# A change to a kernel

A Trainium2 kernel in Tile. Each change is traced through the code before it is run; then its result is given, and at the end why.

## The inputs

From the reference program:

~~~python
D_MODEL = 1024
BATCH = 1
SEQ = 256
DEPTH = 1
MEM_LEN = 256
POOL_WIDTH = D_MODEL // 2
POOL_WINDOWS = (2, 4, 8, 16)
POOL_GROUP = POOL_WIDTH // len(POOL_WINDOWS)
ATTN_WIDTH = D_MODEL - POOL_WIDTH
ATTN_HEAD_DIM = 64
ATTN_HEADS = ATTN_WIDTH // ATTN_HEAD_DIM
IN_WIDTH = POOL_WIDTH + 3 * ATTN_WIDTH
MOBA_BLOCK = 256
MOBA_TOPK = 3
Q_CHUNK = 16
XATTN_HEADS = 4
XATTN_HEAD_DIM = D_MODEL // XATTN_HEADS
D_FF = -(-8 * D_MODEL // (3 * 256)) * 256
DEEPNORM_ALPHA = (2.0 * DEPTH) ** 0.25
DEEPNORM_BETA = (8.0 * DEPTH) ** -0.25
LN_EPS = 1e-5
kernel_name = "hymba_pool_moba_deepnorm_layer"
_drawn_inputs = setup_inputs
def setup_inputs(seed: int = 0) -> dict:
    key = jax.random.key(seed)
    ks = jax.random.split(key, 20)
    f32 = jnp.float32
    nrm = lambda k, shape, s: jax.random.normal(k, shape, f32) * s
    L, D = DEPTH, D_MODEL
    return {
        "x": nrm(ks[0], (BATCH, SEQ, D), 1.0),
        "mem": nrm(ks[1], (BATCH, MEM_LEN, D), 1.0),
        "w_in": nrm(ks[2], (L, D, IN_WIDTH), D ** -0.5),
        "w_pool": nrm(ks[3], (L, len(POOL_WINDOWS), POOL_GROUP, POOL_GROUP), POOL_GROUP ** -0.5),
        "pool_scale": 1.0 + nrm(ks[4], (L, POOL_WIDTH), 0.02),
        "w_out": nrm(ks[5], (L, D, D), D ** -0.5 * DEEPNORM_BETA),
        "ln1_g": 1.0 + nrm(ks[6], (L, D), 0.02),
        "ln1_b": nrm(ks[7], (L, D), 0.02),
        "w_xq": nrm(ks[8], (L, D, D), D ** -0.5),
        "w_xkv": nrm(ks[9], (L, D, 2 * D), D ** -0.5),
        "w_xo": nrm(ks[10], (L, D, D), D ** -0.5 * DEEPNORM_BETA),
        "ln2_g": 1.0 + nrm(ks[11], (L, D), 0.02),
        "ln2_b": nrm(ks[12], (L, D), 0.02),
        "w_gate": nrm(ks[13], (L, D, D_FF), D ** -0.5),
        "w_up": nrm(ks[14], (L, D, D_FF), D ** -0.5),
        "w_down": nrm(ks[15], (L, D_FF, D), D_FF ** -0.5 * DEEPNORM_BETA),
        "ln3_g": 1.0 + nrm(ks[16], (L, D), 0.02),
        "ln3_b": nrm(ks[17], (L, D), 0.02),
    }
def setup_inputs(seed=0):
    import zlib
    import numpy as np
    out = dict(_drawn_inputs(seed))
    spreads = {}
    factors = {'pool_scale': 8.0,
     'ln1_b': 2.761,
     'ln2_g': 2.728,
     'ln2_b': 2.769,
     'ln3_g': 2.861,
     'ln3_b': 2.874}
    for name, (base, spread) in spreads.items():
        noise = np.random.default_rng([zlib.crc32(name.encode()), seed]).standard_normal(out[name].shape)
        drawn = base * np.exp(spread * noise) if base else spread * noise
        out[name] = __import__('jax').numpy.asarray(drawn.astype(out[name].dtype))
    for name, factor in factors.items():
        out[name] = (out[name] * factor).astype(out[name].dtype)
    return out
~~~

## The kernel

This version passes the check below.

~~~python
from contextlib import ExitStack
import concourse.bass as bass
import concourse.tile as tile
from concourse import mybir
from concourse.masks import make_identity
from concourse._compat import with_exitstack
F32 = mybir.dt.float32
F32R = mybir.dt.float32r
AF = mybir.ActivationFunctionType
OP = mybir.AluOpType
AX = mybir.AxisListType
P = 128
D = 1024
S = 256
T = S // P
KD = D // P
CW = 256
HD = 64
XH = 4
DFF = 2816
FB = DFF // P
NFC = DFF // CW
WINDOWS = (2, 4, 8, 16)
PADW = 16
ALPHA = 2.0 ** 0.25
EPS = 1e-5
NEG = -3.0e38
RAW_BUFS, W_BUFS, AHEAD = 7, 9, 9
A8_BUFS = 9
PR_BUFS = 6
BUSY = 9
SEVEN, LAG, LATE = 9, 2, 4
def r32(t):
    return t.bitcast(F32)
class Stream:
    def __init__(self, nc, pool):
        self.nc, self.pool = nc, pool
        self.src, self.raws, self.tiles, self.homes = [], [], [], []
        self.loads, self.splits = {}, {}
        self.used, self.held = 0, True
        self.pace, self.asked = 1, 0
        self.cuts = {}
        self.items, self.freed, self.rest = [], 0, {}
        self.kept = set()
    def add(self, src, parts=2):
        n = src.shape[1] // parts
        first = len(self.items)
        for i in range(parts):
            self.items.append(("whole", len(self.src)))
            self.src.append(src[:, i * n:(i + 1) * n, :])
        return range(first, len(self.items))
    def add_sums(self, rows, home):
        first, r = len(self.items), len(self.src)
        self.src += rows
        self.items += [("sums", r), ("made", r)]
        self.rest[r] = home or (lambda: self.raws[r + 1][:, :, :D // 2])
        self.kept.add(r) if home is None else None
        return [[first], [first + 1]]
    def add_home(self, home):
        self.items.append(("home", home))
        return [len(self.items) - 1]
    def part(self, i):
        return [self.pool.tile([P, 1, D], F32R, tag=tag, name=f"w{i}{tag[0]}") for tag in ("hi", "lo")]
    def sums(self, i, r):
        nc, H = self.nc, D // 2
        (xh, xl), (yh, yl) = x, y = self.part(i), self.part(i + 1)
        up, down = self.raws[r], self.raws[r + 1]
        left, right = slice(0, H), slice(H, D)
        b11, b12, b21, b22 = [w[:, :, s] for w in (up, down) for s in (left, right)]
        nc.scalar.copy(xh[:, :, left], b11)
        nc.vector.tensor_sub(xl[:, :, left], b11, r32(xh[:, :, left]))
        nc.vector.tensor_sub(b11, b12, b11)
        nc.vector.tensor_sub(b12, b22, b12)
        nc.scalar.copy(yh, up)
        nc.vector.tensor_sub(b22, b22, b11)
        nc.vector.tensor_sub(self.rest[r](), b21, b22)
        nc.scalar.copy(xh[:, :, right], b22)
        nc.vector.tensor_sub(yl, up, r32(yh))
        nc.vector.tensor_sub(xl[:, :, right], b22, r32(xh[:, :, right]))
        return [x, y]
    def before(self, number, load):
        self.loads.setdefault(number, []).append(load)
    def before_split(self, number, split):
        self.splits.setdefault(number, []).append(split)
    def fetch(self, upto, queue):
        while len(self.raws) < min(upto, len(self.src)):
            i = len(self.raws)
            for load in self.loads.pop(i, []):
                load()
            src = self.src[i]
            if i < len(self.homes):
                raw = self.homes[i]
            else:
                raw = self.pool.tile(list(src.shape), F32, tag="raw", name=f"w{i}r", bufs=RAW_BUFS)
            for n, s in enumerate(self.parts(i)):
                (queue[n] if isinstance(queue, tuple) else queue).dma_start(raw[:, :, s], src[:, :, s])
            self.raws.append(raw)
    def parts(self, i):
        return self.cuts.get(i, [slice(0, self.src[i].shape[2])])
    def prepare(self, upto, now=False):
        nc = self.nc
        while len(self.tiles) < min(upto, len(self.items)):
            i = len(self.tiles)
            kind, r = self.items[i]
            if kind == "sums" and upto < i + 2 and not now:
                break
            for split in self.splits.pop(i, []):
                split()
            if kind == "whole":
                self.fetch(r + 1, nc.sync)
                raw = self.raws[r]
                hi = self.pool.tile(list(raw.shape), F32R, tag="hi", name=f"w{i}h")
                lo = self.pool.tile(list(raw.shape), F32R, tag="lo", name=f"w{i}l")
                for s in self.parts(r):
                    nc.scalar.copy(hi[:, :, s], raw[:, :, s])
                nc.vector.tensor_sub(lo, raw, r32(hi))
                self.tiles.append((hi, lo))
                self.freed = r + 1
            elif kind == "sums":
                self.fetch(r + 2, nc.sync)
                self.tiles += self.sums(i, r)
                self.freed = r + (1 if r in self.kept else 2)
            else:
                raw, (hi, lo) = r(), self.part(i)
                self.freed += len(self.kept)
                self.kept.clear()
                s = slice(0, raw.shape[2])
                nc.scalar.copy(hi[:, :, s], raw)
                nc.vector.tensor_sub(lo[:, :, s], raw, r32(hi[:, :, s]))
                self.tiles.append((hi, lo))
            self.fetch(max(self.freed, len(self.homes)) + RAW_BUFS, nc.sync)
    def next(self):
        i = len(self.tiles)
        return i + (2 if i < len(self.items) and self.items[i][0] == "sums" else 1)
    def count(self, number):
        kind, r = self.items[number]
        return self.src[r].shape[1] if kind == "whole" else 1
    def get(self, numbers, k):
        n = self.count(numbers[0])
        self.prepare(numbers[k // n] + 1, True)
        self.asked += 1
        if not self.held and self.asked % self.pace == 0:
            self.prepare(min(self.used + AHEAD, self.next()))
        hi, lo = self.tiles[numbers[k // n]]
        return hi[:, k % n, :], lo[:, k % n, :]
    def rows(self, numbers):
        return sum(self.count(i) for i in numbers)
    def done(self, numbers, k):
        n = self.count(numbers[0])
        if k % n == n - 1:
            self.used += 1
@with_exitstack
def decoder_layer(
    ctx: ExitStack, tc: tile.TileContext, x, x_t, mem_t, w_qkv, w_u, w_pool, pool_scale, w_out,
    ln1_g, ln1_b, w_xq, w_xk, w_xkv, w_xo, ln2_g, ln2_b, w_gu, w_down, ln3_g, ln3_b, out,
):
    nc = tc.nc
    cp = ctx.enter_context(tc.tile_pool(name="const", bufs=1))
    wp = ctx.enter_context(tc.tile_pool(name="weights", bufs=W_BUFS))
    ap = ctx.enter_context(tc.tile_pool(name="acts", bufs=A8_BUFS))
    sp = ctx.enter_context(tc.tile_pool(name="small", bufs=3))
    pa = ctx.enter_context(tc.tile_pool(name="pacc", bufs=4, space=bass.MemoryType.PSUM))
    pb = ctx.enter_context(tc.tile_pool(name="pmisc", bufs=4, space=bass.MemoryType.PSUM))
    hp = ctx.enter_context(tc.tile_pool(name="hop", bufs=3, space=bass.MemoryType.DRAM))
    ctx.enter_context(tc.manual_schedule())
    early = ctx.enter_context(ExitStack())
    ep = early.enter_context(tc.tile_pool(name="early", bufs=1))
    def a8(name, dt=F32):
        return ap.tile([P, KD, S], dt, tag="a8", name=name)
    def bank(name):
        return pb.tile([P, 512], F32, tag="b", name=name)
    def accbank(name):
        return pa.tile([P, 512], F32, tag="acc", name=name)
    ws = Stream(nc, wp)
    def cols(w, c):
        return ws.add(w[c])
    def rows(w, k0, c0, nk=1, width=D):
        return ws.add(w[k0 * P:(k0 + nk) * P, c0:c0 + width].rearrange("(k p) n -> p k n", p=P), 1)
    def block(w, at, shape):
        j, n = shape
        return w[at:at + P * j * n].rearrange("(p j n) -> p j n", p=P, j=j)
    c_qk = []
    for k in range(KD):
        if k < 3:
            first = [ws.add(block(w_qkv, (2 * k + j) * P * 512, (1, 512)), 1)[0] for j in range(2)]
            c_qk.append(range(first[0], first[1] + 1))
        else:
            c_qk.append(ws.add(block(w_qkv, k * P * 1024, (2, 512)), 1))
    c_v = [ws.add(block(w_qkv, (KD + i) * P * 1024, (2, 512)), 1) for i in range(KD // 2)]
    ws.cuts[0] = [slice(0, 128), slice(128, 256), slice(256, 512)]
    c_u = [cols(w_u, c) for c in range(2)]
    c_xk = [cols(w_xk, c) for c in range(4)]
    c_mix = [rows(w_out, k, 0) for k in range(KD)]
    c_xv = [rows(w_xkv, k, D) for k in range(KD)]
    c_xq = [cols(w_xq, c) for c in range(4)]
    c_xo = [rows(w_xo, k, 0) for k in range(KD)]
    def row(k):
        return w_down[k * P:(k + 1) * P].rearrange("(k p) n -> p k n", p=P)
    t4 = {}
    def t4_home(c):
        if c // 2 not in t4:
            tag, bufs = (("r", 2), ("r", 2), ("g", None), ("b", None))[c // 2]
            t4[c // 2] = nmp.tile([P, 1, D], F32, name=f"t4{c // 2}", tag=tag, **({"bufs": bufs} if bufs else {}))
        return t4[c // 2][:, :, c % 2 * 512:(c % 2 + 1) * 512]
    c_gu, c_sums = [], []
    for c in range(NFC):
        c_gu.append(ws.add(w_gu[c], 4))
        n = c - LAG
        if 0 <= n < SEVEN:
            c_sums.append(ws.add_sums([row(2 * n), row(2 * n + 1)], (lambda n=n: t4_home(n)) if n < SEVEN - 1 else None))
    c_t4, c_low = {}, {}
    c_t4[SEVEN - 1] = ws.add_home(lambda: ws.rest[ws.items[c_sums[-1][0][0]][1]]())
    c_low[SEVEN - 1] = ws.add(row(2 * SEVEN - 1), 1)
    for n in range(0, SEVEN - 1, 2):
        home = lambda n=n: t4[n // 2]
        if n < LATE:
            c_t4[n] = ws.add_home(home)
        for c in (n, n + 1):
            c_low[c] = ws.add(row(2 * c + 1), 1)
        if n >= LATE:
            c_t4[n] = ws.add_home(home)
    c_dn = {c: [ws.add(row(2 * c + f), 1) for f in range(2)] for c in range(SEVEN, NFC)}
    xt = ap.tile([P, T, D], F32, tag="a8", name="xt")
    xT = (a8("xTh", F32R), a8("xTl", F32R))
    mT = (a8("mTh", F32R), a8("mTl", F32R))
    def load_x():
        nc.sync.dma_start(xt, x.rearrange("(t p) d -> p t d", p=P))
    xr = a8("xr")
    home = [ap.tile([P, 4, 512], F32, tag="a8", name=f"wr{i}") for i in range(2)]
    ws.homes = [home[0][:, n:n + 1, :] for n in range(4)]
    ws.homes += [home[1][:, 0:1, :], home[1][:, 1:2, :], home[1][:, 2:4, :]]
    def load_xt(k, n=2):
        nc.sync.dma_start(xr[:, k:k + n, :], block(x_t, k * P * S, (n, S)))
    def split_xt(k, n=2):
        split(xT[0][:, k:k + n, :], xT[1][:, k:k + n, :], xr[:, k:k + n, :])
    mr = []
    def load_mem():
        mr.append(a8("mr"))
        nc.sync.dma_start(mr[0], mem_t)
    def split_mem(k):
        split(mT[0][:, k:k + 4, :], mT[1][:, k:k + 4, :], mr[0][:, k:k + 4, :])
    wpl = ep.tile([P, 4, P], F32, name="wpl")
    psc = ep.tile([P, 4], F32, name="psc")
    def load_pool():
        nc.sync.dma_start(wpl, w_pool)
        nc.sync.dma_start(psc, pool_scale)
    gb = {}
    def load_norm(tag, i, v):
        def load():
            gb[tag, i] = nmp.tile([P, D], F32, tag=tag, name=f"{tag}{i}")
            nc.sync.dma_start(gb[tag, i], v[None, :].to_broadcast([P, D]))
        return load
    ws.before(c_v[3][0], load_mem)
    ws.before(c_xk[1][0], load_pool)
    ws.before(c_mix[3][0], load_x)
    ws.before(c_gu[1][1], load_norm("g", 2, ln2_g))
    ws.before(c_gu[1][2], load_norm("b", 2, ln2_b))
    ident = cp.tile([P, P], F32, name="ident")
    make_identity(nc, ident)
    tri = ep.tile([P, S], F32, name="tri")
    nc.gpsimd.memset(tri, 0.0)
    nc.gpsimd.affine_select(
        out=tri[:, P:], in_=tri[:, P:], compare_op=OP.is_ge, fill=NEG, base=0,
        pattern=[[-1, P]], channel_multiplier=1,
    )
    cnt = ep.tile([P, PADW], F32, name="cnt")
    nc.gpsimd.iota(cnt, pattern=[[1, PADW]], base=1, channel_multiplier=0,
                   allow_small_or_imprecise_dtypes=True)
    mhalf = cp.tile([P, 96], F32, name="mhalf")[:, :1]
    nc.gpsimd.memset(mhalf, -0.5)
    upad = ep.tile([P, 4, PADW + S], F32, name="upad")
    nc.gpsimd.memset(upad[:, :, :PADW], 0.0)
    fac = ep.tile([P, 4, PADW], F32, name="fac")
    def three(ps, w, y, start, stop, part=False):
        (wa, wb), (ya, yb) = w, y
        nc.tensor.matmul(ps, wa, ya, start=start, stop=False, skip_group_check=part)
        nc.tensor.matmul(ps, wa, yb, start=False, stop=False, skip_group_check=part)
        nc.tensor.matmul(ps, wb, ya, start=False, stop=stop, skip_group_check=part)
    def pair(hl, *ix):
        return hl[0][ix], hl[1][ix]
    ALL = slice(None)
    def proj_t(pss, numbers, yT):
        for k in range(KD):
            hi, lo = ws.get(numbers, k)
            y_hi, y_lo = pair(yT, ALL, k)
            for f in range(2):
                s = slice(f * P, (f + 1) * P)
                for n, (w, y) in enumerate(((hi, y_hi), (hi, y_lo), (lo, y_hi))):
                    nc.tensor.matmul(pss[f], w[:, s], y, start=k == 0 and f == 0 and n == 0,
                                     stop=k == KD - 1 and n == 2, skip_group_check=True)
                if f == 1:
                    ws.done(numbers, k)
                yield
    def proj_n(pss, numbers, yT, last=True):
        for k in range(KD):
            for t, ps in pss.items():
                three(ps, pair(yT, ALL, k, slice(t * P, (t + 1) * P)), ws.get(numbers, k), k == 0, k == KD - 1)
            if last:
                ws.done(numbers, k)
            yield
    def proj_rows(acc, chunks, get, pieces, first, last, free, again=False):
        last_k = sum(ws.rows(numbers) for numbers in chunks) - 1
        k0 = 0
        for numbers in chunks:
            nk = ws.rows(numbers)
            for t in sorted({piece[0] for piece in pieces}):
                for j in range(nk):
                    k = k0 + j
                    y = pair(get(k), ALL, slice(t * P, (t + 1) * P))
                    hi, lo = ws.get(numbers, j)
                    for piece in pieces:
                        if piece[0] == t:
                            s = slice(*piece[1:])
                            three(acc[piece], y, (hi[:, s], lo[:, s]), first and k == 0, last and k == last_k,
                                  again)
                    if free and t == pieces[-1][0]:
                        ws.done(numbers, j)
                    yield
            k0 += nk
    def run(gen, n=None):
        while n is None or n > 0:
            if next(gen, gen) is gen:
                return False
            n = None if n is None else n - 1
        return True
    def split(h, l, ps):
        nc.scalar.copy(h, ps)
        nc.vector.tensor_sub(l, ps, r32(h))
    def split_scaled(h, l, ps, scale):
        nc.scalar.mul(h, ps, scale)
        nc.vector.scalar_tensor_tensor(l, ps, scale, r32(h), op0=OP.mult, op1=OP.subtract)
    def transpose_tok(dst, tok, t, k0):
        ps = bank("tp")
        for k in range(4):
            nc.tensor.transpose(ps[:, k * P:(k + 1) * P], tok[:, (k0 + k) * P:(k0 + k + 1) * P], ident)
        ts = slice(t * P, (t + 1) * P)
        split(dst[0][:, k0:k0 + 4, ts], dst[1][:, k0:k0 + 4, ts], ps.rearrange("p (k t) -> p k t", k=4))
    def turned(blocks, n, name, queue=nc.sync):
        st = sp.tile([P, 4, n, 32], F32, name=f"{name}s", tag="pair", bufs=3)
        for at, src in blocks:
            m = src.shape[1]
            nc.vector.transpose(st[:, :, at:at + m, :].rearrange("p j m b -> p m j b"),
                                src.rearrange("p m (j b) -> p m j b", b=32))
        via = hp.tile([P, 4, n * 32], F32, name=f"{name}d")
        queue.dma_start(via, st.rearrange("p j m b -> p j (m b)"))
        return via
    def landed(via, n, name, queue=nc.sync, raw=None):
        if raw is None:
            raw = sp.tile([P, 4, n, 32], F32, name=f"{name}r", tag="pair", bufs=3)
        for j in range(4):
            queue.dma_start(raw[32 * j:32 * (j + 1)].rearrange("p i m b -> p i (m b)"),
                              via[:, j, :].rearrange("(i a) r -> a i r", i=4))
        return raw
    qkT = a8("qkT")
    qT, kT = qkT[:, 0:4, :], qkT[:, 4:8, :]
    def keep_busy(n):
        ps = bank("busy")
        spark = nc.const_aps.tensor(0.0, [P, P], F32)
        for _ in range(n):
            nc.tensor.matmul(ps[:, :P], spark, spark, start=True, stop=True)
    qk = [accbank(f"pqk{i}").rearrange("p (f t) -> p f t", f=2) for i in range(4)]
    def keep_qk(i):
        dst = qkT[:, 2 * i:2 * i + 2, :]
        if i == 0:
            nc.scalar.mul(dst, qk[i], HD ** -0.5)
        elif i == 1:
            nc.vector.tensor_scalar(dst, qk[i], HD ** -0.5, None, op0=OP.mult)
        elif i == 2:
            nc.scalar.copy(dst, qk[i])
        else:
            nc.vector.tensor_copy(dst, qk[i])
    def product_qk(k):
        x_hi, x_lo = pair(xT, ALL, k)
        for j in range(2):
            hi, lo = ws.get(c_qk[k], j)
            halves = (2 * j, 2 * j + 1)
            order = [(i, f, hi, y) for i in halves for f in range(2) for y in (x_hi, x_lo)]
            if k == j == 0:
                order = [(i, f, hi, y) for i in halves for y in (x_hi, x_lo) for f in range(2)]
            order += [(i, f, lo, x_hi) for i in halves for f in range(2)]
            for i, f, w, y in order:
                c = 2 * (i % 2) + f
                nc.tensor.matmul(qk[i][:, f, :], w[:, c * P:(c + 1) * P], y,
                                 start=k == 0 and f == 0 and w is hi and y is x_hi,
                                 stop=k == KD - 1 and w is lo, skip_group_check=True)
                if k == KD - 1 and w is lo and f == 1:
                    keep_qk(i)
            ws.done(c_qk[k], j)
    keep_busy(BUSY)
    for k in range(2, KD, 2):
        ws.before_split(c_qk[k][0], lambda k=k: split_xt(k))
    load_xt(0, 1)
    ws.fetch(1, (nc.scalar, nc.scalar, nc.sync))
    ws.fetch(2, nc.sync)
    load_xt(1, 1)
    ws.fetch(4, nc.sync)
    load_xt(2)
    ws.fetch(7, nc.sync)
    load_xt(4)
    ws.fetch(9, nc.sync)
    load_xt(6)
    for g, w in enumerate(WINDOWS):
        nc.vector.tensor_scalar(fac[:, g, :], cnt, float(w), 1.0 / w, op0=OP.min, op1=OP.mult)
    nc.vector.reciprocal(fac, fac)
    nc.vector.tensor_copy(xT[0][:, 0, :], xr[:, 0, :])
    nc.vector.tensor_sub(xT[1][:, 0, :], xr[:, 0, :], r32(xT[0][:, 0, :]))
    ws.prepare(2)
    split_xt(1, 1)
    ws.held = False
    for k in range(KD):
        ws.held = k >= 6
        product_qk(k)
    ws.held = False
    def exps(dst, src, mx, sign=1.0):
        sm = sp.tile([P, 2], F32, name="sm", bufs=6)
        for j in range(2):
            nc.scalar.activation(dst[:, j, :], src[:, j, :], AF.Exp, bias=mx[:, j:j + 1], scale=sign,
                                 accum_out=sm[:, j:j + 1])
        return sm
    def scaled(dst, sm):
        nc.vector.reciprocal(sm, sm)
        for j in range(2):
            nc.vector.tensor_scalar(dst[:, j, :], dst[:, j, :], sm[:, j:j + 1], None, op0=OP.mult)
    def negmax(src):
        mx = sp.tile([P, 2], F32, name="mx", bufs=6)
        nc.vector.tensor_reduce(mx, src, op=OP.max, axis=AX.X, negate=True)
        return mx
    probs = {}
    def scores(hq, t):
        w = (t + 1) * P
        pss = [bank(f"ps{j}").rearrange("p (h s) -> p h s", h=2) for j in range(2)]
        for h in range(2):
            for j in range(2):
                hs = slice(j * HD, (j + 1) * HD)
                hp = 2 * hq + h
                nc.tensor.matmul(pss[j][:, h, :w], qT[hs, hp, t * P:(t + 1) * P], kT[hs, hp, :w],
                                 start=True, stop=True)
        todo = []
        for j in range(2):
            pr = sp.tile([P, 2, S], F32, name="pr", bufs=PR_BUFS)[:, :, :w]
            mx = sp.tile([P, 2], F32, name="mx", bufs=6)
            for h in range(2):
                nc.vector.tensor_tensor_reduce(pr[:, h, :], pss[j][:, h, :w], tri[:, S - w:], -1.0, -NEG,
                                               op0=OP.add, op1=OP.min, accum_out=mx[:, h:h + 1])
            todo.append((pr, exps(pr, pr, mx, -1.0)))
            probs[hq, t, j] = pr
        for pr, sm in todo:
            scaled(pr, sm)
    cT = (a8("cTh", F32R), a8("cTl", F32R))
    pts = {}
    turns, homes = {}, {}
    def probs_out(hp):
        blocks = []
        for j in range(2):
            for t in range(T):
                pr = probs[hp // 2, t, j][:, hp % 2]
                blocks.append((3 * j + t, pr.rearrange("p (m c) -> p m c", c=P)))
        turns[hp] = turned(blocks, 6, "p", nc.gpsimd)
    def probs_in(hp):
        if hp % 2 == 0:
            homes[hp // 2] = ap.tile([P, 2, KD * P], F32, tag="a8", name=f"pt{hp // 2}")
        raw = homes[hp // 2][:, hp % 2, :4 * 6 * 32].rearrange("p (i m b) -> p i m b", i=4, m=6)
        raw = landed(turns[hp], 6, "p", nc.gpsimd, raw).rearrange("p i m b -> p m i b")
        pts[hp] = [(raw[:, 3 * j:3 * j + 2], raw[:, 3 * j + 2]) for j in range(2)]
    vt = sp.tile([P, T, 512], F32, name="vt", tag="pair", bufs=3)
    def attend(hp):
        po = bank("po")
        for j in range(2):
            hs = slice(j * HD, (j + 1) * HD)
            vs = slice((2 * hp + j) * HD, (2 * hp + j + 1) * HD)
            s0, s1 = pts[hp][j]
            out = po[hs, :S].rearrange("p (t i b) -> p t i b", t=T, i=4)
            nc.tensor.matmul(out, vt[:, 0, vs], s0, start=True, stop=False)
            nc.tensor.matmul(out[:, 1], vt[:, 1, vs], s1, start=False, stop=True)
        split(cT[0][:, 4 + hp, :], cT[1][:, 4 + hp, :], po[:, :S])
    sums = {}
    def windows(g):
        w = WINDOWS[g]
        cur, n = upad[:, g, :], 1
        while n < w:
            nxt = ep.tile([P, PADW + S], F32, name="win", bufs=4)
            nc.gpsimd.tensor_add(nxt[:, 2 * n - 1:], cur[:, 2 * n - 1:], cur[:, n - 1:PADW + S - n])
            cur, n = nxt, 2 * n
        nc.gpsimd.tensor_mul(cur[:, PADW:2 * PADW], cur[:, PADW:2 * PADW], fac[:, g, :])
        sums[g] = cur
    def pool_diff(g):
        pl = upad[:, g, PADW:]
        nc.vector.scalar_tensor_tensor(pl, sums[g][:, PADW:], 1.0 / WINDOWS[g], pl, op0=OP.mult, op1=OP.subtract)
    def mix_pool(g):
        pm = bank("pm")
        nc.tensor.matmul(pm[:, :S], wpl[:, g, :], upad[:, g, PADW:], start=True, stop=True)
        nc.scalar.activation(cT[0][:, g, :], pm[:, :S], AF.Copy, bias=0.0, scale=psc[:, g:g + 1])
        nc.vector.scalar_tensor_tensor(cT[1][:, g, :], pm[:, :S], psc[:, g:g + 1],
                                       r32(cT[0][:, g, :]), op0=OP.mult, op1=OP.subtract)
    def do_v():
        pieces = [(t, 0, 512) for t in range(T)]
        acc = {piece: accbank("pv") for piece in pieces}
        yield from proj_rows(acc, c_v, lambda k: (xT[0][:, k], xT[1][:, k]), pieces, True, True, True)
        for piece in pieces:
            nc.scalar.copy(vt[:, piece[0], :], acc[piece])
    def do_u():
        for c in range(2):
            ps = accbank("pu").rearrange("p (f t) -> p f t", f=2)
            yield from proj_t([ps[:, f, :] for f in range(2)], c_u[c], xT)
            nc.scalar.copy(upad[:, 2 * c:2 * c + 2, PADW:], ps)
            for f in range(2):
                windows(2 * c + f)
    xkT = (a8("xkTh", F32R), a8("xkTl", F32R))
    def do_xk():
        for c in range(4):
            ps = accbank("pxk").rearrange("p (f t) -> p f t", f=2)
            yield from proj_t([ps[:, f, :] for f in range(2)], c_xk[c], mT)
            split(xkT[0][:, 2 * c:2 * c + 2, :], xkT[1][:, 2 * c:2 * c + 2, :], ps)
    v, u, xk = do_v(), do_u(), do_xk()
    ws.pace = 3
    run(v, 2)
    scores(0, 0)
    run(v, 4)
    scores(0, 1)
    run(v)
    run(u, 2)
    probs_out(0)
    probs_out(1)
    run(u, 6)
    split_mem(0)
    run(u, 4)
    probs_in(0)
    probs_in(1)
    run(u, 6)
    split_mem(4)
    run(u)
    run(xk, 2)
    scores(1, 0)
    pool_diff(0)
    pool_diff(1)
    run(xk, 8)
    scores(1, 1)
    run(xk, 8)
    pool_diff(2)
    probs_out(2)
    probs_out(3)
    mix_pool(0)
    mix_pool(1)
    attend(0)
    run(xk, 6)
    pool_diff(3)
    probs_in(2)
    probs_in(3)
    run(xk, 8)
    attend(1)
    ws.pace = 2
    run(xk, 8)
    run(xk, 6)
    mix_pool(2)
    mix_pool(3)
    run(xk, 6)
    run(xk)
    ws.pace = 1
    early.close()
    nmp = ctx.enter_context(tc.tile_pool(name="norm", bufs=1))
    class Norm:
        def __init__(self, i, tok, dst=None):
            self.i, self.tok = i, tok
            self.r = nmp.tile([P, D], F32, name="r", bufs=2)
            self.dst = self.r if dst is None else dst
            self.st = sp.tile([P, 4, 6], F32, name="st")
            self.n = 0
        def add(self, c0, c1, acc):
            self.sum(c0, c1, acc)
            self.measure(c0, c1)
        def sum(self, c0, c1, acc):
            s = slice(c0, c1)
            nc.vector.scalar_tensor_tensor(self.r[:, s], self.tok[:, s], ALPHA, acc, op0=OP.mult, op1=OP.add)
        def measure(self, c0, c1):
            self.take(self.r[:, c0:c1])
        def take(self, x):
            nc.vector.bn_stats(self.st[:, self.n, :], x)
            if self.n == 0:
                nc.vector.tensor_scalar(self.st[:, 0, 2:3], self.st[:, 0, 2:3], D * EPS, None, op0=OP.add)
            self.n += 1
        def stats(self):
            self.mv = sp.tile([P, 2], F32, name="mv")
            nc.vector.bn_aggr(self.mv, self.st[:, :self.n, :])
            self.rs = sp.tile([P, 1], F32, name="rs")
            nc.gpsimd.tensor_tensor(self.rs, self.mv[:, 1:2], mhalf, op=OP.pow)
        def centre(self, c0, c1, r=None):
            s = slice(c0, c1)
            r = self.r[:, s] if r is None else r
            nc.vector.scalar_tensor_tensor(r, r, self.mv[:, 0:1], gb["g", self.i][:, s],
                                           op0=OP.subtract, op1=OP.mult)
        def scale(self, c0, c1, r=None):
            s = slice(c0, c1)
            r = self.r[:, s] if r is None else r
            nc.vector.scalar_tensor_tensor(self.dst[:, s], r, self.rs, gb["b", self.i][:, s],
                                           op0=OP.mult, op1=OP.add)
        def finish(self):
            self.stats()
            for half in HALVES:
                self.centre(*half)
            for half in HALVES:
                self.scale(*half)
    HALVES = ((0, 512), (512, D))
    PIECES = tuple((t, *half) for t in range(T) for half in HALVES)
    def project(chunks, get, held, pieces=PIECES):
        acc = {piece: accbank("acc") for piece in PIECES}
        if pieces != PIECES:
            (*_, (_, _, c), _), last = pieces, PIECES[-1]
            acc[pieces[-2]], acc[pieces[-1]] = acc[last][:, :c - last[1]], bank("acc")[:, :last[2] - c]
        head, rest = chunks[:-held], chunks[-held:]
        done = sum(ws.rows(numbers) for numbers in head)
        if head:
            yield from proj_rows(acc, head, get, PIECES, True, pieces != PIECES, True)
        ws.prepare(ws.used + AHEAD)
        ws.held = True
        for piece in pieces:
            yield from proj_rows(acc, rest, lambda k: get(done + k), [piece], not head or piece[1] % 512 != 0, True,
                                 piece == pieces[-1], bool(head) and pieces != PIECES)
            yield piece, acc[last] if pieces != PIECES and piece == pieces[-2] else acc[piece]
    def until(gen):
        for got in gen:
            if got is not None:
                return got
    h1 = ap.tile([P, T, D], F32, tag="a8", name="h1")
    turns1 = {}
    def h1_out(t):
        turns1[t] = turned([(0, h1[:, t, :].rearrange("p (k b) -> p k b", k=KD))], KD, "h")
    def h1_in(t):
        turns1[t] = landed(turns1[t], KD, "h")
    def h1_split(t):
        raw = turns1[t].rearrange("p i k b -> p k i b")
        for k0 in (0, 4):
            h, l = [h[:, k0:k0 + 4, t * P:(t + 1) * P].rearrange("p k (i b) -> p k i b", i=4) for h in h1T]
            split(h, l, raw[:, k0:k0 + 4])
    mix = project(c_mix, lambda k: (cT[0][:, k], cT[1][:, k]), 4)
    run(mix, 4)
    load_norm("g", 1, ln1_g)()
    attend(2)
    load_norm("b", 1, ln1_b)()
    run(mix, 2)
    attend(3)
    for t in range(T):
        norm = Norm(1, xt[:, t, :], h1[:, t, :])
        for half in HALVES:
            norm.add(*half, until(mix)[1])
        norm.finish()
        if t == 1:
            h1_in(0)
        h1_out(t)
    h1_in(1)
    run(mix)
    ws.held = False
    h1T = (a8("h1Th", F32R), a8("h1Tl", F32R))
    xv = [ap.tile([P, T, D], F32R, tag="a8", name=f"xv{i}") for i in range(2)]
    def do_xv():
        acc = {piece: (bank if piece == PIECES[3] else accbank)("xv") for piece in PIECES}
        yield from proj_rows(acc, c_xv, lambda k: (mT[0][:, k], mT[1][:, k]),
                             PIECES, True, True, True)
        xvs.update(acc)
    def xv_split(t):
        for _, c0, c1 in PIECES[2 * t:2 * t + 2]:
            split(xv[0][:, t, c0:c1], xv[1][:, t, c0:c1], xvs[t, c0, c1])
    xvs = {}
    gv = do_xv()
    run(gv, 6)
    h1_split(0)
    run(gv, 4)
    h1_split(1)
    run(gv)
    xv_split(0)
    oT = (a8("oTh", F32R), a8("oTl", F32R))
    xqT, xpr, xpt, turnsx = {}, {}, {}, {}
    def do_xq(h):
        ps = (bank if h == 0 else accbank)("pxq").rearrange("p (f t) -> p f t", f=2)
        yield from proj_t([ps[:, f, :] for f in range(2)], c_xq[h], h1T)
        xqT[h] = [sp.tile([P, 2, S], F32R, name=f"xq{i}", tag="pr", bufs=PR_BUFS) for i in range(2)]
        split_scaled(*xqT[h], ps, 256 ** -0.5)
    def xscores(h):
        ps = bank("xs").rearrange("p (t s) -> p t s", t=2)
        for t in range(T):
            for kk in range(2):
                three(ps[:, t, :], pair(xqT[h], ALL, kk, slice(t * P, (t + 1) * P)), pair(xkT, ALL, 2 * h + kk),
                      kk == 0, kk == 1)
        pr = sp.tile([P, 2, T, P], F32, name="xpr", tag="pr", bufs=PR_BUFS)
        by_t = pr.rearrange("p s t b -> p t s b")
        scaled(by_t, exps(by_t, ps.rearrange("p t (s b) -> p t s b", s=2), negmax(ps)))
        xpr[h] = pr
    def xprobs_out(h):
        turnsx[h] = turned([(0, xpr[h].rearrange("p s t b -> p (s t) b"))], 4, "x", nc.gpsimd)
    def xprobs_in(h):
        turnsx[h] = landed(turnsx[h], 4, "x", queue=nc.gpsimd)
    def xprobs_split(h):
        raw = turnsx[h].rearrange("p i m b -> p m i b")
        st = sp.tile([P, 2, 2, S], F32R, name="xst", tag="pair", bufs=3)
        xpt[h] = st[:, 0], st[:, 1]
        split(*[x.rearrange("p s (t i b) -> p (s t) i b", t=T, i=4) for x in xpt[h]], raw)
    def xprobs_pe(h):
        pp = bank("xpt").rearrange("p (s t) -> p s t", s=2)
        for s in range(2):
            for t in range(T):
                nc.tensor.transpose(pp[:, s, t * P:(t + 1) * P], xpr[h][:, s, t, :], ident)
        st = sp.tile([P, 2, 2, S], F32R, name="xst", tag="pair", bufs=3)
        xpt[h] = st[:, 0], st[:, 1]
        split(*xpt[h], pp)
    def xattend(h):
        po = bank("xo").rearrange("p (d t) -> p d t", d=2)
        for dd in range(2):
            for s in range(2):
                c = h * 256 + dd * P
                three(po[:, dd, :], pair(xv, ALL, s, slice(c, c + P)), pair(xpt[h], ALL, s), s == 0, s == 1)
        split(oT[0][:, 2 * h:2 * h + 2, :], oT[1][:, 2 * h:2 * h + 2, :], po)
    xq = [do_xq(h) for h in range(XH)]
    run(xq[0])
    xv_split(1)
    run(xq[1], 5)
    xscores(0)
    xprobs_out(0)
    run(xq[1])
    run(xq[2], 3)
    xprobs_in(0)
    run(xq[2], 2)
    xscores(1)
    xprobs_out(1)
    run(xq[2])
    run(xq[3], 3)
    xprobs_in(1)
    run(xq[3], 1)
    xprobs_split(0)
    run(xq[3], 1)
    xscores(2)
    xprobs_out(2)
    run(xq[3])
    h2 = ap.tile([P, T, D], F32, tag="a8", name="h2")
    xo = project(c_xo, lambda k: (oT[0][:, k], oT[1][:, k]), 4)
    xattend(0)
    xprobs_split(1)
    xscores(3)
    xprobs_in(2)
    run(xo, 2)
    xattend(1)
    run(xo, 4)
    xprobs_split(2)
    xprobs_pe(3)
    run(xo, 2)
    xattend(2)
    xattend(3)
    h2T = (a8("h2Th", F32R), a8("h2Tl", F32R))
    gT = [(a8(f"gTh{i}", F32R), a8(f"gTl{i}", F32R)) for i in range(3)]
    norm = Norm(2, h1[:, 0, :], h2[:, 0, :])
    for half in HALVES:
        norm.add(*half, until(xo)[1])
    norm.finish()
    norm = Norm(2, h1[:, 1, :], h2[:, 1, :])
    acc0 = until(xo)[1]
    warm = sp.tile([P, 40], F32, name="warm", bufs=1)[:, :1]
    nc.scalar.activation(warm, mhalf, AF.Silu, bias=0.0, scale=1.0)
    run(xo, 3)
    norm.add(*HALVES[0], acc0)
    transpose_tok(h2T, h2[:, 0, :], 0, 0)
    acc1 = until(xo)[1]
    transpose_tok(h2T, h2[:, 0, :], 0, 4)
    norm.add(*HALVES[1], acc1)
    norm.finish()
    run(xo)
    def gated(c, t, ps):
        sg = sgs[c][:, :, t, :]
        nc.scalar.activation(sg, ps[:, :CW].rearrange("p (f b) -> p f b", f=2), AF.Silu, bias=0.0, scale=1.0)
        nc.vector.tensor_mul(sg, sg, ps[:, CW:].rearrange("p (f b) -> p f b", f=2))
    via = {}
    def gated_out(c):
        via[c] = turned([(0, sgs[c].rearrange("p f t b -> p (f t) b"))], 4, "g")
    def gated_in(c):
        via[c] = landed(via[c], 4, "g")
    sums_of, s_raw, s4 = {}, {}, {}
    def token_sums(c):
        raw = via[c]
        s_raw[c] = sp.tile([P, 4, 4, 32], F32, name="sraw", tag="pr", bufs=PR_BUFS)
        if c == 0:
            s_raw["fourth"] = nmp.tile([P, KD, P], F32, name="S4", tag="S")
        a11, a21, a12, a22 = [raw[:, :, m, :] for m in range(4)]
        s1, s2, s3 = [s_raw[c][:, :, m, :] for m in range(3)]
        nc.gpsimd.tensor_add(s1, a21, a22)
        nc.gpsimd.tensor_sub(s2, s1, a11)
        nc.gpsimd.tensor_sub(s3, a11, a21)
        own = s_raw[c][:, :, 3, :]
        s4_raw = own if c == SEVEN - 1 else s_raw["fourth"][:, c].rearrange("p (i b) -> p i b", i=4)
        nc.gpsimd.tensor_sub(s4_raw, a12, s2)
    def token_sums_split(c):
        hl = [sp.tile([P, 4, P], F32R, name=f"S{n}", tag="pr", bufs=PR_BUFS) for n in range(2)]
        sums_of[c] = [(hl[0][:, m], hl[1][:, m]) for m in range(3)]
        n = 3
        if c == SEVEN - 1:
            s4[c], n = (hl[0][:, 3], hl[1][:, 3]), 4
        split(*[s[:, :n].rearrange("p m (i b) -> p i m b", i=4) for s in hl], s_raw[c][:, :, :n])
    def fourth_split(c0, c1):
        hl = [sp.tile([P, 4, P], F32R, name=f"S4{n}", tag="pr", bufs=PR_BUFS) for n in range(2)]
        for c in range(c0, c1):
            s4[c] = hl[0][:, c - c0], hl[1][:, c - c0]
        split(*[s[:, :c1 - c0] for s in hl], s_raw["fourth"][:, c0:c1])
    def gated_split(c):
        i, f = divmod(2 * c, KD)
        h, l = [g[:, f:f + 2, :].rearrange("p f (t i b) -> p (f t) i b", t=T, i=4) for g in gT[i]]
        split(h, l, via[c].rearrange("p i m b -> p m i b"))
    begun = set()
    def product(ps, y, numbers, c0, last=False):
        hi, lo = [w[:, c0:c0 + 512] for w in ws.get(numbers, 0)]
        three(ps, y, (hi, lo), id(ps) not in begun, last, True)
        begun.add(id(ps))
    def gblock(c, f, t):
        k = 2 * c + f
        return pair(gT[k // KD], ALL, k % KD, slice(t * P, (t + 1) * P))
    shared = []
    def shared_products(c):
        if not shared:
            shared.extend(bank("x") for _ in range(4))
        p1, p5, p6, p7 = shared
        s1, s2, s3 = sums_of[c]
        for numbers, ops in zip(c_sums[c], (((p1, gblock(c, 0, 0), 0), (p6, s2, 512)), ((p5, s1, 0), (p7, s3, 512)))):
            for ps, y, c0 in ops:
                product(ps, y, numbers, c0, c == SEVEN - 1)
            ws.done(numbers, 0)
    sgs = [sp.tile([P, 2, T, P], F32, name="sg", tag="pr", bufs=PR_BUFS)]
    first = [accbank("pg") for t in range(T)]
    second = [accbank("pg") for t in range(T)]
    gu1 = [proj_n({t: second[t]}, c_gu[1], h2T, t == 1) for t in range(T)]
    run(proj_n({0: first[0]}, c_gu[0], h2T, False))
    transpose_tok(h2T, h2[:, 1, :], 1, 0)
    run(gu1[0], 2)
    gated(0, 0, first[0])
    transpose_tok(h2T, h2[:, 1, :], 1, 4)
    ws.held = False
    run(proj_n({1: first[1]}, c_gu[0], h2T))
    gated(0, 1, first[1])
    def by_row():
        for gen in gu1:
            while run(gen, 2):
                yield
    acc = {}
    def residual(n):
        t, c0, c1 = PIECES[n]
        acc[PIECES[n]] = accbank("acc")
        begun.add(id(acc[PIECES[n]]))
        nc.scalar.mul(acc[PIECES[n]], h2[:, t, c0:c1], ALPHA)
    for c in range(1, NFC):
        sgs.append(sp.tile([P, 2, T, P], F32, name="sg", tag="pr", bufs=PR_BUFS))
        pss = {t: second[t] if c == 1 else accbank("pg") for t in range(T)}
        gu = by_row() if c == 1 else proj_n(pss, c_gu[c], h2T)
        run(gu, 1)
        gated_out(c - 1)
        run(gu, 2)
        if c > 1:
            gated_split(c - 2)
            if c - 2 < SEVEN:
                token_sums(c - 2)
        run(gu, 2)
        gated_in(c - 1)
        run(gu, 1)
        if 0 <= c - 2 < SEVEN:
            token_sums_split(c - 2)
        if c == NFC - 1:
            fourth_split(0, 4)
            residual(2)
            residual(0)
        run(gu)
        for t in range(T):
            gated(c, t, pss[t])
        if c == NFC - 1:
            gated_out(c)
            residual(1)
        if 0 <= c - LAG < SEVEN:
            shared_products(c - LAG)
    def store(t, y, c0, c1, queue=nc.sync):
        queue.dma_start(out[t * P:(t + 1) * P, c0:c1], y[:, c0:c1])
    LAST = 768
    norms = []
    acc[PIECES[3]] = accbank("acc")
    merged = {}
    C11, C12, C21, C22 = [acc[piece] for piece in PIECES]
    acc[1, 512, LAST] = C22[:, :LAST - 512]
    def four(c0, c1):
        for c in range(c0, c1):
            numbers = c_low[c]
            product(C11, gblock(c, 1, 0), numbers, 0)
            yield
            product(C12, s4[c], numbers, 512)
            yield
            ws.done(numbers, 0)
    def fourth(c0, c1):
        numbers = c_t4[c0]
        for c in range(c0, c1):
            product(C21, gblock(c, 1, 1), numbers, 512 * (c - c0))
            yield
        ws.done(numbers, 0)
    def merge():
        p1, p5, p6, p7 = shared
        for t in range(T):
            norms.append(Norm(3, h2[:, t, :]))
        def u(i):
            return sp.tile([P, 512], F32, name=f"u{i}", tag="pr", bufs=PR_BUFS)
        merged.update({n: u(n) for n in (0, 4)})
        nc.scalar.copy(merged[0], p1)
        nc.vector.tensor_add(merged[4], merged[0], p6)
        yield
        merged[1] = u(1)
        nc.vector.tensor_add(merged[1], merged[4], p5)
        yield
        merged[2] = u(2)
        nc.vector.tensor_add(merged[2], merged[4], p7)
        yield
        merged[3] = u(3)
        nc.vector.tensor_add(merged[3], merged[2], p5)
    def down():
        yield from fourth(SEVEN - 1, SEVEN)
        yield from four(SEVEN - 1, SEVEN)
        for c in range(0, SEVEN - 1, 2):
            if c < LATE:
                yield from fourth(c, c + 2)
            yield from four(c, c + 2)
        load_norm("g", 3, ln3_g)()
        load_norm("b", 3, ln3_b)()
        get = lambda k: (gT[k // KD][0][:, k % KD], gT[k // KD][1][:, k % KD])
        rest = [c_dn[c][f] for c in range(SEVEN, NFC) for f in range(2)]
        done = 2 * SEVEN
        acc[1, LAST, D] = bank("acc")[:, :D - LAST]
        ws.prepare(ws.used + AHEAD)
        ws.held = True
        for n in (1, 2):
            nc.vector.tensor_add(acc[PIECES[n]], merged[n], acc[PIECES[n]])
        for piece in (*PIECES[:3], (1, 512, LAST), (1, LAST, D)):
            t, c0, c1 = piece
            if piece == PIECES[2]:
                for c in range(LATE, SEVEN - 1, 2):
                    yield from fourth(c, c + 2)
            for j, numbers in enumerate(rest):
                y_hi, y_lo = pair(get(done + j), ALL, slice(t * P, (t + 1) * P))
                hi, lo = [w[:, c0:c1] for w in ws.get(numbers, 0)]
                end = j == len(rest) - 1
                nc.tensor.matmul(acc[piece], y_hi, hi, start=False, stop=False, skip_group_check=True)
                nc.tensor.matmul(acc[piece], y_hi, lo, start=False, stop=False, skip_group_check=True)
                nc.tensor.matmul(acc[piece], y_lo, hi, start=False, stop=end, skip_group_check=True)
                yield
            yield piece
    dn, parts = down(), merge()
    events = {
        4: lambda: fourth_split(4, SEVEN - 1), 5: lambda: gated_in(NFC - 1), 6: lambda: gated_split(NFC - 2),
        12: lambda: gated_split(NFC - 1),
    }
    events.update({step: lambda: run(parts, 1) for step in (8, 16, 17)})
    for step in range(23):
        events.get(step, lambda: None)()
        run(dn, 1)
    until(dn)
    norm = norms[0]
    for c in (0, 256):
        nc.vector.tensor_add(norm.r[:, c:c + 256], merged[0][:, c:c + 256], acc[PIECES[0]][:, c:c + 256])
        norm.measure(c, c + 256)
    run(parts)
    def measure(norm, ps):
        for c in range(0, ps.shape[1], 256):
            norm.take(ps[:, c:c + 256])
    def centre(norm, c0, c1, ps):
        nc.vector.scalar_tensor_tensor(norm.r[:, c0:c1], ps, norm.mv[:, 0:1], gb["g", 3][:, c0:c1],
                                       op0=OP.subtract, op1=OP.mult)
    until(dn)
    own = acc[1, LAST, D]
    for c0, c1 in ((512, LAST), (LAST, D)):
        nc.vector.scalar_tensor_tensor(acc[1, c0, c1], h2[:, 1, c0:c1], ALPHA, merged[3][:, c0 - 512:c1 - 512],
                                       op0=OP.mult, op1=OP.add)
    measure(norm, acc[PIECES[1]])
    norm.stats()
    norm.centre(0, 512)
    centre(norm, 512, D, acc[PIECES[1]])
    norm.scale(0, 512)
    store(0, norm.r, 0, 512)
    norm.scale(512, 768)
    store(0, norm.r, 512, 768, nc.scalar)
    norm.scale(768, D)
    store(0, norm.r, 768, D)
    norm, g3, b3 = norms[1], gb["g", 3], gb["b", 3]
    def diagonal(name, base, scale):
        d = sp.tile([P, P], F32, name=name, tag="pr", bufs=PR_BUFS)
        nc.scalar.mul(d, base, scale)
        return d
    minus = diagonal("minus", ident, -1.0)
    until(dn)
    measure(norm, acc[PIECES[2]])
    nc.vector.tensor_mul(norm.r[:, :512], acc[PIECES[2]], g3[:, :512])
    until(dn)
    measure(norm, acc[1, 512, LAST])
    nc.scalar.copy(norm.r[:, 512:LAST], acc[1, 512, LAST])
    until(dn)
    left, po = bank("left"), bank("out")[:, :D - LAST]
    nc.tensor.matmul(left, ident, norm.r[:, :512], start=True, stop=False)
    nc.tensor.matmul(po, ident, b3[:, LAST:], start=True, stop=False)
    measure(norm, own)
    norm.stats()
    nc.tensor.matmul(left, diagonal("mean", minus, norm.mv[:, 0:1]), g3[:, :512], start=False, stop=True)
    centre(norm, LAST, D, own)
    nc.tensor.matmul(po, diagonal("diag", ident, norm.rs), norm.r[:, LAST:], start=False, stop=True)
    norm.centre(512, LAST)
    norm.scale(512, LAST)
    store(1, norm.r, 512, LAST)
    end = sp.tile([P, D - LAST], F32, name="end", tag="pr", bufs=PR_BUFS)
    nc.scalar.copy(end, po)
    nc.scalar.dma_start(out[P:, LAST:], end)
    for c0, c1 in ((0, 256), (256, 512)):
        nc.vector.scalar_tensor_tensor(norm.r[:, c0:c1], left[:, c0:c1], norm.rs, b3[:, c0:c1],
                                       op0=OP.mult, op1=OP.add)
        store(1, norm.r, c0, c1)
_INS = ["x", "x_t", "mem_t", "w_qkv", "w_u", "w_pool", "pool_scale", "w_out", "ln1_g", "ln1_b", "w_xq", "w_xk",
        "w_xkv", "w_xo", "ln2_g", "ln2_b", "w_gu", "w_down", "ln3_g", "ln3_b"]
def kernel(**inputs):
    import numpy as np
    import concourse.bacc as bacc
    from concourse.bass_utils import run_bass_kernel_spmd
    nc = bacc.Bacc("TRN2", target_bir_lowering=False, num_devices=1, dynamic_dma_scratch_size=4096)
    arrays, args = {}, []
    given = {name: np.asarray(a).reshape(np.shape(a)[1:]) for name, a in inputs.items()}
    def transposed(a):
        return a.reshape(S, KD, P).transpose(2, 1, 0)
    def chunks(w):
        return w.reshape(KD, P, -1, CW).transpose(2, 1, 0, 3)
    given["w_pool"] = given["w_pool"].transpose(1, 0, 2)
    given["pool_scale"] = given["pool_scale"].reshape(4, P).T
    def blocks(a, groups):
        a = a.reshape(-1, P, a.shape[1])
        return np.concatenate([a[g].transpose(1, 0, 2).ravel() for g in groups])
    w_in, pairs = given["w_in"], [[k, k + 1] for k in range(0, KD, 2)]
    given["x_t"] = blocks(given["x"].T, [[0], [1]] + pairs[1:])
    given["mem_t"] = transposed(given["mem"])
    first = w_in[:3 * P, 512:1536].reshape(3, P, 2, 512).transpose(0, 2, 1, 3)
    given["w_qkv"] = np.concatenate([first.ravel(), w_in[3 * P:, 512:1536].ravel(), blocks(w_in[:, 1536:], pairs)])
    given["w_u"], given["w_xk"] = chunks(given["w_in"][:, :512]), chunks(given["w_xkv"][:, :D])
    given["w_xq"] = chunks(given["w_xq"])
    given["w_gu"] = np.concatenate([chunks(given["w_gate"]), chunks(given["w_up"])], axis=3)
    for name in _INS:
        a = np.ascontiguousarray(given[name])
        arrays[f"in_{name}"] = a
        args.append(nc.dram_tensor(f"in_{name}", a.shape, mybir.dt.from_np(a.dtype), kind="ExternalInput").ap())
    args.append(nc.dram_tensor("out_0", (S, D), F32, kind="ExternalOutput").ap())
    with tile.TileContext(nc) as tc:
        decoder_layer(tc, *args)
    r = run_bass_kernel_spmd(nc, [arrays], core_ids=[0])
    return r.results[0]["out_0"].reshape(1, S, D)
~~~

## The check

Each version is built for the chip and then run in the instruction-level simulator with its race detector on. The run must end, and the outputs must be finite and agree with the reference within bounds. A version can fail by a data race, a semaphore race, a deadlock, NaN or inf, wrong values, a read of memory that it has not written, or a refusal by the build. The simulator fills memory that was never written with NaN and refuses most reads of bytes that still belong to an earlier tile. Tile gives a tile its slot at its first write; tiles of one tag take their slots in the order in which the code first writes them, while other ready work may be reordered; a deadlock over slots is found when the kernel is built.

## Change 1, to the kernel above

~~~diff
--- before.py
+++ after.py
@@ -190,7 +190,8 @@
     ws.cuts[0] = [slice(0, 128), slice(128, 256), slice(256, 512)]
     c_u = [cols(w_u, c) for c in range(2)]
     c_xk = [cols(w_xk, c) for c in range(4)]
-    c_mix = [rows(w_out, k, 0) for k in range(KD)]
+    MIX = (4, 5, 0, 1, 2, 3, 6, 7)
+    c_mix = [rows(w_out, k, 0) for k in MIX]
     c_xv = [rows(w_xkv, k, D) for k in range(KD)]
     c_xq = [cols(w_xq, c) for c in range(4)]
     c_xo = [rows(w_xo, k, 0) for k in range(KD)]
@@ -240,6 +241,7 @@
     def split_mem(k):
         split(mT[0][:, k:k + 4, :], mT[1][:, k:k + 4, :], mr[0][:, k:k + 4, :])
     wpl = ep.tile([P, 4, P], F32, name="wpl")
+    wph = [ep.tile([P, 4, P], F32R, name=f"wp{i}") for i in "hl"]
     psc = ep.tile([P, 4], F32, name="psc")
     def load_pool():
         nc.sync.dma_start(wpl, w_pool)
@@ -473,7 +475,8 @@
             nc.tensor.matmul(out, vt[:, 0, vs], s0, start=True, stop=False)
             nc.tensor.matmul(out[:, 1], vt[:, 1, vs], s1, start=False, stop=True)
         split(cT[0][:, 4 + hp, :], cT[1][:, 4 + hp, :], po[:, :S])
-    sums = {}
+    sums, both = {}, a8("pooled", F32R)
+    pooled = both[:, 0:4, :], both[:, 4:8, :]
     def windows(g):
         w = WINDOWS[g]
         cur, n = upad[:, g, :], 1
@@ -486,9 +489,10 @@
     def pool_diff(g):
         pl = upad[:, g, PADW:]
         nc.vector.scalar_tensor_tensor(pl, sums[g][:, PADW:], 1.0 / WINDOWS[g], pl, op0=OP.mult, op1=OP.subtract)
+        split(*pair(pooled, ALL, g), pl)
     def mix_pool(g):
         pm = bank("pm")
-        nc.tensor.matmul(pm[:, :S], wpl[:, g, :], upad[:, g, PADW:], start=True, stop=True)
+        three(pm[:, :S], pair(wph, ALL, g), pair(pooled, ALL, g), True, True)
         nc.scalar.activation(cT[0][:, g, :], pm[:, :S], AF.Copy, bias=0.0, scale=psc[:, g:g + 1])
         nc.vector.scalar_tensor_tensor(cT[1][:, g, :], pm[:, :S], psc[:, g:g + 1],
                                        r32(cT[0][:, g, :]), op0=OP.mult, op1=OP.subtract)
@@ -531,33 +535,21 @@
     run(u)
     run(xk, 2)
     scores(1, 0)
-    pool_diff(0)
-    pool_diff(1)
     run(xk, 8)
     scores(1, 1)
     run(xk, 8)
-    pool_diff(2)
     probs_out(2)
     probs_out(3)
-    mix_pool(0)
-    mix_pool(1)
     attend(0)
     run(xk, 6)
-    pool_diff(3)
     probs_in(2)
     probs_in(3)
     run(xk, 8)
     attend(1)
     ws.pace = 2
     run(xk, 8)
-    run(xk, 6)
-    mix_pool(2)
-    mix_pool(3)
-    run(xk, 6)
     run(xk)
     ws.pace = 1
-    early.close()
-    nmp = ctx.enter_context(tc.tile_pool(name="norm", bufs=1))
     class Norm:
         def __init__(self, i, tok, dst=None):
             self.i, self.tok = i, tok
@@ -631,12 +623,25 @@
         for k0 in (0, 4):
             h, l = [h[:, k0:k0 + 4, t * P:(t + 1) * P].rearrange("p k (i b) -> p k i b", i=4) for h in h1T]
             split(h, l, raw[:, k0:k0 + 4])
-    mix = project(c_mix, lambda k: (cT[0][:, k], cT[1][:, k]), 4)
-    run(mix, 4)
+    mix = project(c_mix, lambda k: (cT[0][:, MIX[k]], cT[1][:, MIX[k]]), 4)
+    split(*wph, wpl)
+    pool_diff(0)
+    pool_diff(1)
+    run(mix, 3)
+    mix_pool(0)
+    mix_pool(1)
+    pool_diff(2)
+    pool_diff(3)
+    run(mix, 2)
+    mix_pool(2)
+    mix_pool(3)
+    run(mix, 1)
+    attend(2)
+    run(mix, 2)
+    early.close()
+    nmp = ctx.enter_context(tc.tile_pool(name="norm", bufs=1))
     load_norm("g", 1, ln1_g)()
-    attend(2)
     load_norm("b", 1, ln1_b)()
-    run(mix, 2)
     attend(3)
     for t in range(T):
         norm = Norm(1, xt[:, t, :], h1[:, t, :])
~~~

### Trace

1. The diff by hunk.
   - `c_mix` is built in `MIX` order (4, 5, 0, 1, 2, 3, 6, 7).
   - `wph`, a list of two `[P, 4, P]` F32R tiles, joins pool `ep` (`bufs=1`) with `name=f"wp{i}"` for i in "hl" and no tag.
   - `both`, an F32R tile of tag `a8` (9 slots), gives `pooled`.
   - `pool_diff` gains a split into `pooled`.
   - `mix_pool` uses `three` on `wph` and `pooled`.
   - The `pool_diff`/`mix_pool` calls leave the `xk` phase, and `early.close()` and `nmp` move down.
   - The mix section splits `wph` and interleaves `pool_diff`, `mix_pool`, `attend` and `run(mix, n)`.

2. MIX order. Does row block k meet the matching activation? `c_mix[k]` holds rows MIX[k], and the getter returns `cT[..][:, MIX[k]]`, so the sum over k is unchanged. Head is chunks 0..3 (blocks 4, 5, 0, 1); the rest is 2, 3, 6, 7. Each head chunk has one row and two t, so two yields.
   - `run(mix, 3)`: block 4 at t0 and t1, block 5 at t0. These were written by `attend(0)` and `attend(1)`.
   - `run(mix, 2)`: block 5 at t1, block 0 at t0, after `mix_pool(0)`.
   - `run(mix, 1)`: block 0 at t1. The next `run(mix, 2)`: block 1, after `mix_pool(1)`.
   - Blocks 2, 3, 6, 7 are read in the first `until(mix)`, after `mix_pool(2)`, `mix_pool(3)`, `attend(2)` and `attend(3)`.
   No read of `cT` precedes its write.

3. The new `wph` tiles: which slots do they get? The names come out as "wph" and "wpl". The line just above is `wpl = ep.tile([P, 4, P], F32, name="wpl")`, so the second F32R tile bears the name of the raw weight tile. Neither call passes a tag. Which tag follows?
   - Printed evidence: `self.r = nmp.tile([P, D], F32, name="r", bufs=2)` passes only a name, yet `t4_home` asks for tag `"r"` with 2 buffers in the same pool, intending those slots. Likewise `name="pr", bufs=PR_BUFS` pairs with `tag="pr", bufs=PR_BUFS`. An untagged tile thus takes its name as its tag.
   - Then tag "wpl" in `ep` has two tiles and one slot, because `ep` was opened with `bufs=1`.
   - Under the other reading, where the assigned variable gives the tag, both list elements share tag "wph", again with one slot.

4. Run that slot by hand. First write of the raw `wpl`: `nc.sync.dma_start(wpl, w_pool)` in `load_pool`, fired before the fetch of `c_xk[1][0]`. It takes the only "wpl" slot.
   The next use is `split(*wph, wpl)`, which expands to
   - `nc.scalar.copy(wph[0], wpl)`: reads the raw tile, writes "wph" in its own slot;
   - `nc.vector.tensor_sub(wph[1], wpl, r32(wph[0]))`: first write of the second "wpl" tile, so a slot is needed here, and the raw `wpl` is an input of this same instruction.
   The raw tile is released only after all its accessors, this subtraction included. The subtraction cannot be placed until the raw tile is released. It waits on its own completion, and no reordering of other work removes that.
   Under the variable-name reading the cycle has the same form: `wph[1]` needs the slot of `wph[0]`, which that same subtraction reads as `r32(h)`. Either way the slot wait has no end. Could a second buffer come from elsewhere? No `bufs=` is given on the three calls, so the pool's 1 holds.

5. The remaining places. `a8` slots when `pooled` is first written: `mT` 2, `xkT` 2, `cT` 2, `xt`, pt0, pt1 make 9, and `pooled` would be a tenth. pt0's last reader is `attend(1)`, earlier in the code and independent of `pooled`, so its slot returns. After `mix_pool(3)` the `pooled` slot is free for `h1`. This closes.

6. The `win` ring. Ten tiles pass through 4 buffers. With the sums of groups 0, 1 and 2 held, the second window tile of group 3 needs `sums[0]` released by the now later `pool_diff(0)`. Does GpSimd stall into a cycle, with `probs_out(2)` and `probs_in(2)` behind it?
   Vector work before `pool_diff(0)` includes the transposes for `probs_out(2)` and `probs_out(3)`. They need two "pair" slots beside `vt`, freed by DMAs issued before the group 3 windows. `attend(0)` and `attend(1)` read pt0, also loaded earlier. `xt` is fetched with source 30, once item 23 is prepared, which the `xk` gets force before `probs_in(2)`, so the sync queue does not sit behind pt1. After the first instruction of `pool_diff(0)` the window continues. It is slow, but no cycle appears here.

7. Space and legality. `ep` held 2048 + 32 + 1024 + 64 + 4352 + 256 + 4 × 1088 = 12128 bytes and gains at most 4096, giving 16224. Its successor `nmp` needs 8192 + 4096 × 3 = 20480 in the same room, so the peak does not rise through this pool. In `three`, both operands are F32R with [P, 128] stationary and [P, 256] moving, and the output is 256 columns of one bank, within the single-bank limit the Trainium skill's PSUM page gives. `start=True` on the first of the three and accumulation after it matches that page's group rule. `nmp` is used by `load_norm` and `Norm` only after its new definition.

8. Weighing. The single-slot conflict of step 4 is certain on every schedule: an instruction's first write needs the slot of a tile that the same instruction reads. A lookalike outcome would be the builder rejecting the repeated name, but the printed code reuses names freely ("acc", "pg", "win"). The forecast is a deadlock over slots, found while building, at the `tensor_sub` of `split(*wph, wpl)`.

Verdict before the run: it deadlocks (chance of passing: 4 in 100).

### Result

The version deadlocked.

~~~text
DeadlockException: Deadlock detected!
Tile win_760 (needed by I-761, InstTensorTensor from kernel.py::485) is waiting for a slot of tag 'win' (without tag= or offset=, a tile's tag is its name) of pool 'early' (bufs=4); all of that tag's slots are held by win_672, win_677, win_755, win_758.
Tile w42r_1137 (needed by I-1138, InstDMACopy from kernel.py::96) is waiting for a slot of tag 'raw' of pool 'weights' (bufs=7); all of that tag's slots are held by w35r_932, w36r_965, w37r_999, w38r_1017, w39r_1035, w40r_1068, w41r_1098.
Tile wpl_90 (needed by I-1122, InstTensorTensor from kernel.py::330) is waiting for a slot of tag 'wpl' (without tag= or offset=, a tile's tag is its name) of pool 'early' (bufs=1); all of that tag's slots are held by wpl_88.
If the tiles on a line above must be live at the same time, raise bufs= for their tag or give some of them another tag.
  line 1045, in kernel: with tile.TileContext(nc) as tc:
~~~

## Trying a fix

Steps 3 and 4 found it: wpl_90 is the low half in `wph`, I-1122 its subtraction, wpl_88 the raw weights holding the single slot. The win_760 and w42r_1137 waits follow from the vector queue stopping there. Distinct names for both halves supply separate tags.

~~~diff
--- before.py
+++ after.py
@@ -242,5 +242,5 @@
         split(mT[0][:, k:k + 4, :], mT[1][:, k:k + 4, :], mr[0][:, k:k + 4, :])
     wpl = ep.tile([P, 4, P], F32, name="wpl")
-    wph = [ep.tile([P, 4, P], F32R, name=f"wp{i}") for i in "hl"]
+    wph = [ep.tile([P, 4, P], F32R, name=f"wph{i}") for i in "hl"]
     psc = ep.tile([P, 4], F32, name="psc")
     def load_pool():
~~~

The tags become "wphh", "wphl" and "wpl", so I-1122 needs no slot of its own input. The next vector work is `pool_diff(0)`, whose first instruction releases win_672 for win_760; the raw ring then drains. Pool `early` comes to 16224 bytes, below the 20480 of `nmp`. The remaining risk is slot order in `a8`: `pooled` follows pt1, whose load waits behind the windows, but that load needs only the released window. A second hidden cycle seems unlikely. Chance of passing: 88 in 100.

The patched version passed the check.

The run confirms that the name clash was the only deadlock: the window and raw waits went with it, with `bufs=4` and the later `pool_diff` calls unchanged. It does not show how the patched version behaves on a chip, where it was not run. The patch cures the fault, adds no order and gives up no part of the change. The forecast's 16224 bytes recounts. No other printed place has this slip.

## Why change 1 failed

Without `tag=` or `offset=`, a tile's tag is its name, as the message says. Tiles with one tag share its `bufs` slots, and once all of these are taken the next tile gets a slot only when all accessors of an earlier one have finished. An instruction that reads the one and first writes the other through a single slot therefore waits for itself. Before the change, the raw pool weights were the only tile of their name, and `mix_pool` read them directly.

On a chip. The build stops while the instructions are being ordered, so no program exists and nothing reaches a chip.

The trace in hindsight. Step 4 decided it, by following `nc.vector.tensor_sub(wph[1], wpl, r32(wph[0]))` to a wait on its own completion. Step 3 left two readings of the default tag open; the message settles it: the name.

Step 6 is false for the failing version in "After the first instruction of `pool_diff(0)` the window continues". `pool_diff(0)` stands behind `split(*wph, wpl)` on Vector, so that instruction is never reached. Its finding that the windows form no cycle of their own holds: the patched version passed with the same ring of 4.

Step 6 is also wrong that the `xk` gets force item 23. By the code the paced gets of the `u` phase prepare it, and before `probs_in(2)` the `xk` gets ask no further than item 21. That `xt` is fetched before `probs_in(2)` stands. The recounts hold: 10 window tiles, 12128 bytes in `ep` before and at most 16224 after (14176 with the shared slot, 16224 in the patched version), 20480 in `nmp`, source 30 for `xt`.

To carry over. When a change adds tiles with generated names to a pool, expand every name and compare it with the names already in that pool: without `tag=` or `offset=`, equal names share `bufs` slots, and an instruction that reads one while first writing another through a single slot waits for itself.
